# A change to a kernel

A Trainium2 kernel in raw Bass. Each change is traced through the code before it is run; then its result is given, and at the end why.

## The inputs

From the reference program:

~~~python
D_MODEL = 1024
BATCH = 1
SEQ = 512
DEPTH = 2
CHUNK = 64
Q_BLOCK = 128
EPS = 1e-6
ML_HEADS = 4
ML_HD = 256
ML_W = ML_HEADS * ML_HD
ML_CONV = 4
GLA_HEADS = 4
GLA_DK = 64
GLA_DV = 128
GLA_WK = GLA_HEADS * GLA_DK
GLA_W = GLA_HEADS * GLA_DV
GLA_RANK = 16
GLA_TAU = 16.0
DSA_HEADS = 4
DSA_HD = 128
DSA_W = DSA_HEADS * DSA_HD
IDX_HEADS = 8
IDX_DIM = 64
TOPK_MAX = 256
REL_BUCKETS = 32
REL_MAX_DIST = 128
D_MIX = ML_W + GLA_W + DSA_W
COLUMN_LAYOUT = (
    ('ml_q', ML_W), ('ml_k', ML_W), ('ml_v', ML_W), ('ml_o', ML_W), ('ml_z', ML_W),
    ('ml_i', ML_HEADS), ('ml_f', ML_HEADS),
    ('gla_q', GLA_WK), ('gla_k', GLA_WK), ('gla_v', GLA_W), ('gla_a', GLA_RANK), ('gla_r', GLA_W),
    ('dsa_q', DSA_W), ('dsa_k', DSA_W), ('dsa_v', DSA_W), ('dsa_z', DSA_W),
    ('idx_q', IDX_HEADS * IDX_DIM), ('idx_k', IDX_DIM), ('idx_w', IDX_HEADS),
)
N_IN = sum(width for _, width in COLUMN_LAYOUT)
DEPTH_2 = 1
RWKV_HEAD_DIM = 64
DECAY_LORA = 64
N_DIR = 2
def setup_inputs(seed=0):
    out = dict(first_inputs(seed))
    for name, value in second_inputs(seed + 1).items():
        if name != "x":
            out[name + "_2"] = value
    return out
def setup_inputs(seed=0):
    import zlib
    import numpy as np
    out = dict(_drawn_inputs(seed))
    spreads = {}
    factors = {'ml_conv_b': 6.492,
     'ml_b_i': 64.0,
     'ml_norm_g': 3.843,
     'gla_b_a': 8.0,
     'gla_norm_g': 6.122,
     'dsa_q_g': 8.0,
     'dsa_k_g': 8.0,
     'rel_bias': 5.349,
     'rwkv_w2_2': 22.35,
     'rwkv_a2_2': 8.0,
     'rwkv_k_k_2': 16.924,
     'rwkv_k_a_2': 3.056,
     'rwkv_ln_w_2': 15.224,
     'rwkv_ln_b_2': 64.0,
     'da_lq2_2': 3.403,
     'da_lk2_2': 6.97,
     'da_subln_w_2': 12.445,
     'norm_ple_2': 200.0,
     'da_lq1_2': 3.726,
     'da_lk1_2': 3.182,
     'norm_ffn_2': 3.507,
     'rwkv_r_k_2': 3.645}
    for name, (base, spread) in spreads.items():
        noise = np.random.default_rng([zlib.crc32(name.encode()), seed]).standard_normal(out[name].shape)
        drawn = base * np.exp(spread * noise) if base else spread * noise
        out[name] = jnp.asarray(drawn.astype(out[name].dtype))
    for name, factor in factors.items():
        out[name] = (out[name] * factor).astype(out[name].dtype)
    return out
~~~

## The kernel

This version passes the check below. Parts that the changes do not touch are left out, as marked.

~~~python
from contextlib import ExitStack, contextmanager
import math
import concourse.bass as bass
from concourse import mybir
F32 = mybir.dt.float32
F32R = mybir.dt.float32r
ALU = mybir.AluOpType
ACT = mybir.ActivationFunctionType
AX_X = mybir.AxisListType.X
P = 128
S = 512
T = S // P
# ... lines 13 to 26 left out
ML_H, ML_T = 4, 8
# ... lines 28 to 60 left out
        self.eng, self.sem, self.n = eng, sem, 0
    def op(self, ins):
        self.n += 1
        ins.then_inc(self.sem, 1)
# ... lines 65 to 81 left out
class Side:
    def __init__(self, names, tensor=None, scalar=None, vector=None):
        self.names, self.tensor, self.scalar, self.vector = names, tensor, scalar, vector
# ... lines 85 to 92 left out
    return Side([n for side in sides for n in side.names], run(0), run(1), run(2))
def turns(n):
    for _ in range(n):
        yield
# ... lines 97 to 103 left out
def product_stage(nc, m, weights, units, splits=(), all_first=False, side=None, banks=NB, norm=None, begun=None, begun_split=NSPLIT, ahead=(), late=(), held=(), stores=(), scaled=None, arrive=(), arrivals=None, constants=()):
# ... lines 105 to 113 left out
    bank, before, last_in = [], [], {}
# ... lines 115 to 131 left out
    side = side or Side([], *[(lambda eng, sem: iter(())) for _ in range(3)])
    loads = norm or ()
    with stage(nc, *side.names, *(arrivals.names if arrivals else ()), "loaded", "xn_ready", "mm_ready", "tile_free", "granule_used", "act_evac", "dve_evac", "dve_own", "high_ready", "low_ready", "x_high", "late", "stored",
# ... lines 135 to 220 left out
        def _(act):
            def high(g):
                if g >= loaded:
                    act.wait_ge(sem[f"raw{raw_of(g)}_loaded"], loads_of(g))
                act.activation(m.wh[:, split_of(g), :], m.raw[:, raw_of(g), :], ACT.Copy).then_inc(sem["high_ready"], 1)
# ... lines 226 to 234 left out
            for n, (x, h, l) in enumerate(splits[0:4] if scaled else ()):
                act.wait_ge(sem["xn_ready"], n + 1)
                act.activation(h, x, ACT.Copy).then_inc(sem["x_high"], 1)
# ... lines 238 to 241 left out
            for n, (x, h, l) in enumerate(splits):
# ... lines 243 to 246 left out
                act.activation(h, x, ACT.Copy).then_inc(sem["x_high"], 1)
# ... lines 248 to 265 left out
        def _(pool):
            for dst, value in constants:
                pool.memset(dst, value).then_inc(sem["constants_set"], 1)
            for g in range(split, to_split):
# ... lines 270 to 272 left out
                for part in (slice(0, GRAN // 2), slice(GRAN // 2, GRAN)):
                    pool.tensor_tensor(m.wl[:, split_of(g), part], m.raw[:, raw_of(g), part], m.wh[:, split_of(g), part].bitcast(F32),
                                       ALU.subtract).then_inc(sem["low_ready"], 1)
        @block.vector
        def _(dve):
# ... lines 278 to 282 left out
            if scaled:
                by, rstd, program = scaled
                lead = program(dve, sem)
                for n, (x, h, l) in enumerate(splits):
# ... lines 287 to 290 left out
                    if n:
                        x, h, l = splits[n - 1]
                        dve.wait_ge(sem["x_high"], n)
                        dve.tensor_tensor(l, x, h.bitcast(F32), ALU.subtract).then_inc(sem["x_low"], 1)
# ... lines 295 to 297 left out
                dve.tensor_tensor(l, x, h.bitcast(F32), ALU.subtract).then_inc(sem["x_low"], 1)
                for _ in lead:
                    pass
            for n, (x, h, l) in enumerate(() if scaled else splits):
                dve.wait_ge(sem["x_high"], n + 1)
                dve.tensor_tensor(l, x, h.bitcast(F32), ALU.subtract).then_inc(sem["x_low"], 1)
# ... lines 304 to 331 left out
def copy_to(dst, scale=None):
# ... lines 333 to 349 left out
def head_norms(nc, m, items, width, post, rs, eps=None):
    with stage(nc, "sq_ready", "sum_ready", "log_ready", "rstd_ready", "tile_done", "dve_own") as (block, sem):
        g = len(items[0])
        @block.scalar
        def _(act):
# ... lines 355 to 359 left out
            for i in range(len(items)):
                act.wait_ge(sem["sum_ready"], i + 1)
                act.activation(rs[:, i, :], m.ps[:, i % 8, :], ACT.Ln, bias=m.eps if eps is None else eps, scale=1.0 / width).then_inc(sem["log_ready"], 1)
            act.wait_ge(sem["log_ready"], len(items))
            for i in range(len(items)):
                act.activation(rs[:, i, :], rs[:, i, :], ACT.Exp, scale=-0.5).then_inc(sem["rstd_ready"], 1)
# ... lines 366 to 379 left out
def norm_side(m, name, items, width, post, squares, rs, bank, starts, ready, order):
    sq, total, log, rstd, own_n = (f"{name}_{n}" for n in ("sq", "sum", "log", "rstd", "own"))
# ... lines 382 to 394 left out
    def scalar(act, sem):
        turn = 0
        for i in range(len(items) + 1):
# ... lines 398 to 407 left out
            if i:
                act.wait_ge(sem[total], i)
                act.activation(rs[i - 1], m.ps[:, bank, :], ACT.Ln, bias=m.eps, scale=1.0 / width).then_inc(sem[log], 1)
# ... lines 411 to 414 left out
        for n, i in enumerate(order):
            if n and n % 4 == 0:
                yield
            act.activation(rs[i], rs[i], ACT.Exp, scale=-0.5).then_inc(sem[rstd], 1)
    def vector(dve, sem):
        own = Chain(dve, sem[own_n])
        yield from turns(starts[-1] + 3)
        for n, i in enumerate(order):
            if n and n % 4 == 0:
                yield
            dve.wait_ge(sem[rstd], n + 1)
# ... lines 426 to 430 left out
def split_side(name, items):
    high, low = f"{name}_high", f"{name}_low"
    def scalar(act, sem):
        turn = 0
        for turn_at, ready, x, h, l in items:
# ... lines 436 to 440 left out
            act.activation(h, x, ACT.Copy).then_inc(sem[high], 1)
        yield
    def vector(dve, sem):
        turn = 0
        for n, (turn_at, ready, x, h, l) in enumerate(items):
# ... lines 446 to 449 left out
            dve.tensor_tensor(l, x, h.bitcast(F32), ALU.subtract).then_inc(sem[low], 1)
        yield
    return Side([high, low], lambda pe, sem: iter(()), scalar, vector)
def arrival_sides(m, name, bank, gain, xn, squares):
    done, high, low, sq, added, total, log, rstd = (f"{name}_{n}" for n in ("xn", "high", "low", "sq", "added", "sum", "log", "rstd"))
    pairs = KD // 2
    def lead_scalar(act, sem):
# ... lines 457 to 459 left out
        def to_high(k):
            act.wait_ge(sem[done], k + 1)
            act.activation(m.x.high(k), xn[:, k, :], ACT.Copy).then_inc(sem[high], 1)
# ... lines 463 to 475 left out
    def lead_vector(dve, sem):
# ... lines 477 to 481 left out
        for k in range(KD):
# ... lines 483 to 485 left out
            dve.tensor_tensor(m.x.low(k), xn[:, k, :], m.x.high(k).bitcast(F32), ALU.subtract).then_inc(sem[low], 1)
# ... lines 487 to 497 left out
    def scalar(act, sem):
# ... lines 499 to 502 left out
        act.activation(m.tmp[:, 1, :], m.tmp[:, 0, :], ACT.Exp, scale=-0.5).then_inc(sem[rstd], 1)
    nothing = lambda eng, sem: iter(())
    return Side([], nothing, lead_scalar, lead_vector), Side([done, high, low, sq, added, total, log, rstd], tensor, scalar, nothing)
def renormalise_side(m, name, gain, xn, at, inner, jobs):
    done, high, low = (f"{name}_{n}" for n in ("again", "again_high", "again_low"))
    def scalar(act, sem):
        yield from turns(at + 3)
        for k in range(KD):
# ... lines 511 to 517 left out
            act.activation(m.x.high(k), xn[:, k, :], ACT.Copy).then_inc(sem[high], 1)
        yield
    def vector(dve, sem):
# ... lines 521 to 528 left out
        for k in range(KD):
# ... lines 530 to 532 left out
            dve.tensor_tensor(m.x.low(k), xn[:, k, :], m.x.high(k).bitcast(F32), ALU.subtract).then_inc(sem[low], 1)
        yield
    return Side([done, high, low], lambda pe, sem: iter(()), scalar, vector)
def scaled_side(m, name, bank, ends, counts, gain, xn, keep=None, loads=0):
    sq, taken, pair, total, log, rstd, done, high, low = (f"{name}_{n}" for n in ("sq", "taken", "pair", "sum", "log", "rstd", "xn", "high", "low"))
# ... lines 538 to 543 left out
    def scalar(act, sem):
        turn = 0
        for u in range(pairs):
# ... lines 547 to 554 left out
            for k in range(2 * u, 2 * u + 2):
                act.wait_ge(sem[done], k + 1)
                act.activation(m.x.high(k), xn[:, k % 4, :], ACT.Copy).then_inc(sem[high], 1)
# ... lines 558 to 561 left out
        act.activation(m.tmp[:, 1, :] if keep is None else keep, m.tmp[:, 0, :], ACT.Exp, scale=-0.5).then_inc(sem[rstd], 1)
        yield
    def vector(dve, sem):
        turn = 0
        for u in range(pairs):
# ... lines 567 to 584 left out
            for k in range(2 * u, 2 * u + 2):
                dve.wait_ge(sem[high], k + 1)
                dve.tensor_tensor(m.x.low(k), xn[:, k % 4, :], m.x.high(k).bitcast(F32), ALU.subtract).then_inc(sem[low], 1)
        yield
        dve.wait_ge(sem[rstd], 1)
# ... lines 590 to 593 left out
def embed_side(m, bank, ends, counts, act_jobs, gain, dst):
# ... lines 595 to 604 left out
    def scalar(act, sem):
# ... lines 606 to 622 left out
        act.activation(m.rs[:, 2, :], m.tmp[:, 0, :], ACT.Exp, scale=-0.5).then_inc(sem["fin_rstd"], 1)
        yield
    def vector(dve, sem):
        own = Chain(dve, sem["embed_own"])
# ... lines 627 to 649 left out
        for k in range(KD):
            dve.scalar_tensor_tensor(out=dst[:, k, :], in0=m.xT[:, k, :], scalar=gain[:, k:k + 1], in1=m.rs[:, 2, :],
                                     op0=ALU.mult, op1=ALU.mult).then_inc(sem["final"], 1)
        yield
    return Side(["fin_taken", "fin_sq", "fin_sum", "fin_log", "fin_rstd", "sigmoid_ready", "embedded", "embed_own", "final"],
                tensor, scalar, vector)
def conv_silu(m, i):
    cw, cb = m.c1("conv_w", 64), m.c1("conv_b", 16)
# ... lines 658 to 669 left out
def distance_bias_side(m, banks, vec, loads):
    bucket, rel, flip, halves = m.bias_bucket, m.bias_rel, m.bias_flip, m.rs[0:4, 1:3, 0:320]
    def tensor(pe, sem):
# ... lines 673 to 676 left out
        ins.then_inc(sem["vec_ready"], 1)
# ... lines 678 to 680 left out
        for h in range(DSA_H):
            if h >= 2:
                pe.wait_ge(sem["flipped"], h - 1)
            pe.matmul(m.ps[:, banks[h % 2], :], flip, m.bias_toep[:, h, :], start=True, stop=True).then_inc(sem["flip_ready"], 1)
            if h == 1:
                yield from turns(2)
# ... lines 687 to 692 stand in the diff
            act.activation(halves[:, a, :], m.ps[0:4, banks[a], 0:320], ACT.Copy).then_inc(sem["vec_copied"], 1)
        yield from turns(15)
        for h in range(DSA_H):
            act.wait_ge(sem["flip_ready"], h + 1)
            act.activation(m.bias_toep[:, h, :], m.ps[:, banks[h % 2], :], ACT.Copy).then_inc(sem["flipped"], 1)
            if h == 1:
                yield
        yield
    flat = vec.rearrange("h a n -> (h a n)")
    bounce = [(6, ("vec_copied", 2), vec, halves)]
# ... lines 703 to 709 stand in the diff
    zf, ab, lf, F, u, G = mlstm_rows(m)
    em = ab
    def vector(dve, sem):
        own = Chain(dve, sem["gates_dve"])
# ... lines 714 to 717 left out
        own.op(dve.tensor_scalar(zf, m.gate_f, m.c1("b_f", 1)[0:ML_H, :], None, ALU.add))
# ... lines 719 to 722 left out
        own.op(dve.scalar_tensor_tensor(out=lf, in0=zf, scalar=0.0, in1=lf, op0=ALU.min, op1=ALU.subtract))
        own.wait()
        own.op(dve.tensor_tensor_scan(F, m.all_ones[0:ML_H, :], lf, 0.0, ALU.mult, ALU.add))
        own.wait()
        yield
        own.op(dve.scalar_tensor_tensor(out=u, in0=m.gate_i, scalar=m.c1("b_i", 1)[0:ML_H, :], in1=F,
                                        op0=ALU.add, op1=ALU.subtract))
        own.wait()
        own.op(dve.tensor_tensor_scan(G, m.all_ones[0:ML_H, :], u, 0.0, ALU.mult, ALU.max))
# ... lines 732 to 737 stand in the diff
        own = Chain(act, sem["gates_act"])
        yield from turns(7)
        act.wait_ge(sem["z_ready"], 1)
        own.op(act.activation(lf, ab, ACT.Exp, scale=-1.0))
        own.wait()
# ... lines 743 to 748 stand in the diff
            act.wait_ge(sem["dve_evac"], dve_base + i + 1)
            own.op(act.activation(m.ml_qk[:, i, :], m.ml_qk[:, i, :], ACT.Silu))
            if i % 2:
                yield
                yield
    def tensor(pe, sem):
# ... lines 755 to 757 left out
        for j in range(T):
            last = pe.matmul(m.ps[:, bank, j * ML_H:(j + 1) * ML_H], u[:, j * P:(j + 1) * P], m.ident[0:ML_H, 0:ML_H],
                             start=True, stop=True)
        last.then_inc(sem["u_turned"], 1)
    return Side(["gates_dve", "gates_act", "z_ready", "log_ready", "u_ready", "u_turned"], tensor, scalar, vector)
def mlstm_last(m, bank, start):
    den, em, scale = m.ps[0:ML_H, 5, :], m.rows[0:ML_H, 1, :], m.rs[0:ML_H, 2, :]
    def vector(dve, sem):
        own = Chain(dve, sem["last_own"])
        own.op(dve.scalar_tensor_tensor(out=scale, in0=den, scalar=-1.0, in1=em, op0=ALU.mult, op1=ALU.max))
# ... lines 768 to 778 left out
    return Side(["last_own", "den_ready"], tensor, lambda act, sem: iter(()), vector)
def mlstm_side(m, after, act_jobs, dve_jobs, flips=0):
    q, k, v = m.ml_q, m.ml_k, m.ml_v
    zf, ab, lf, F, u, G = mlstm_rows(m)
    sbank, rbank = (6, 1, 2), (7, 0)
    steps = [(h, j) for h in range(ML_H) for j in range(T)]
    def tensor(pe, sem):
# ... lines 786 to 789 left out
                pe.wait_ge(sem["ml_w_ready"], n - 2)
            for kk in range(2):
                last = pe.matmul(m.ps[:, sbank[n % 3], 0:S - j * P], k[:, 2 * h + kk, j * P:(j + 1) * P],
                                 q[:, 2 * h + kk, j * P:S], start=(kk == 0), stop=(kk == 1))
            last.then_inc(sem["ml_qk_ready"], 1)
# ... lines 795 to 810 stand in the diff
        if flips:
            pe.wait_ge(sem["flipped"], flips)
        scores(1)
        for n, (h, j) in enumerate(steps):
            if n + 2 < len(steps):
                scores(n + 2)
            if j == 1 and h + 1 < ML_H:
                head_rows(h + 1)
            pe.wait_ge(sem["ml_w_ready"], n + 1)
            w = m.tmp[:, 2 + n % 2, 0:S - j * P]
# ... lines 821 to 827 stand in the diff
                sums(h - 1)
        sums(ML_H - 1)
    def scalar(act, sem):
        yield from turns(after)
        def numerators(h):
            act.wait_ge(sem["ml_num_done"], T * (h + 1))
            act.activation(m.yT[:, 2 * h:2 * h + 2, :], m.ps[:, 3:5, :], ACT.Copy).then_inc(sem["ml_num_copied"], 1)
        for n, (h, j) in enumerate(steps):
            act.wait_ge(sem["ml_arg_ready"], n + 1)
            a = m.tmp[:, n % 2, 0:S - j * P]
            act.activation(a, a, ACT.Exp, scale=-1.0).then_inc(sem["ml_exp_ready"], 1)
            if h and j == 0:
                numerators(h - 1)
        numerators(ML_H - 1)
    def vector(dve, sem):
        yield from turns(after)
        own = Chain(dve, sem["ml_dve_own"])
        def arguments(n):
            h, j = steps[n]
            if j == 0:
                dve.wait_ge(sem["ml_rows_ready"], h + 1)
            a = m.tmp[:, n % 2, 0:S - j * P]
            if n >= 2:
# ... lines 851 to 858 stand in the diff
        for n, (h, j) in enumerate(steps):
            if n + 1 < len(steps):
                arguments(n + 1)
            a = m.tmp[:, n % 2, 0:S - j * P]
# ... lines 863 to 874 left out
            if j:
                total = m.rs[:, h % 2, (j - 1) * P:S - P]
# ... lines 877 to 885 left out
    return Side(["ml_rows_ready", "ml_qk_ready", "ml_arg_ready", "ml_exp_ready", "ml_w_ready", "ml_num_done", "ml_sum_ready", "ml_sum_used",
                 "ml_num_copied", "ml_dve_own"], tensor, scalar, vector)
def mlstm_norm(m, bank, start):
    gn = m.c1("ml_norm", 8)
    rstd = m.rs[0:ML_H, 2, :]
    def tensor(pe, sem):
# ... lines 892 to 908 stand in the diff
        for h in range(ML_H):
            act.wait_ge(sem["dve_evac"], 2 * h + 2)
            if h:
                act.wait_ge(sem["ml_sum"], h)
            for e in range(2):
                act.activation(m.ml_squares[:, e, :], m.yT[:, 2 * h + e, :], ACT.Square).then_inc(sem["ml_sq"], 1)
            yield from turns(2)
# ... lines 916 to 929 stand in the diff
                x, g = m.yT[:, 2 * h + e, :], gn[:, 2 * h + e:2 * h + e + 1]
                ins = dve.scalar_tensor_tensor(out=x, in0=x, scalar=g, in1=m.ps[:, bank, :], op0=ALU.mult, op1=ALU.mult)
# ... lines 932 to 938 stand in the diff
    ktok, attn, state = m.gla_ktok, m.gla_attn, m.gla_state
    A, B = (m.ps[:, b, :] for b in banks[0:2])
    o = [m.ps[:, b, :] for b in banks[2:6]]
    AB = (A, B)
    gn = m.c1("gla_norm", 4)
    def tensor(pe, sem):
# ... lines 945 to 951 stand in the diff
            pe.wait_ge(sem["scaled"], 2 * i + 2)
            for t in range(T):
                ins = pe.transpose(AB[i][:, t * P:(t + 1) * P], k[:, i, t * P:(t + 1) * P], m.ident)
            ins.then_inc(sem["gla_tr_ready"], 1)
# ... lines 956 to 1003 left out
        for h in range(GLA_H):
# ... lines 1005 to 1009 left out
            pe.matmul(AB[h % 2], m.ones, z[:, h % 2, :] if h < 2 else ek[:, h % 2, :], start=True, stop=True).then_inc(sem["gla_sum"], 1)
    def vector(dve, sem):
        own = Chain(dve, sem["gla_dve"])
# ... lines 1013 to 1064 left out
    def scalar(act, sem):
        own = Chain(act, sem["gla_act"])
# ... lines 1067 to 1074 left out
        for i in range(2):
            act.wait_ge(sem["gla_cum_ready"], i + 1)
            act.activation(ek[:, i, :], eq[:, i, :], ACT.Exp, scale=-1.0 / 16).then_inc(sem["gla_exp_ready"], 1)
            act.wait_ge(sem["gla_exp_ready"], 2 * i + 1)
            act.activation(eq[:, i, :], eq[:, i, :], ACT.Exp, scale=1.0 / 16).then_inc(sem["gla_exp_ready"], 1)
        yield
        for i in range(2):
            act.wait_ge(sem["gla_tr_ready"], i + 1)
            act.activation(ktok[:, i, :], AB[i], ACT.Copy).then_inc(sem["copied"], 1)
# ... lines 1084 to 1088 left out
        for h in range(GLA_H):
# ... lines 1090 to 1092 left out
            act.activation(m.gla_rs[:, h, :], AB[h % 2], ACT.Ln, bias=m.eps, scale=1.0 / 128).then_inc(sem["gla_log"], 1)
        yield
        act.wait_ge(sem["gla_log"], GLA_H)
        for h in range(GLA_H):
            act.activation(m.gla_rs[:, h, :], m.gla_rs[:, h, :], ACT.Exp, scale=-0.5).then_inc(sem["gla_rstd"], 1)
# ... lines 1098 to 1109 left out
        own.op(dve.scalar_tensor_tensor(out=x, in0=x, scalar=(qg if i < DSA_H else kg), in1=rstd, op0=ALU.mult, op1=ALU.mult))
# ... lines 1111 to 1146 left out
        own = Chain(dve, sem["idx_own"])
# ... lines 1148 to 1172 left out
def topk_side(m):
    off = m.dsa_off
    def vector(dve, sem):
        own = Chain(dve, sem["topk_own"])
# ... lines 1177 to 1194 left out
    return Side(["topk_own"], lambda pe, sem: iter(()), lambda act, sem: iter(()), vector)
def dsa_side(m, banks):
    q, k, v, off = m.dsa_q, m.dsa_k, m.dsa_v, m.dsa_off
    sbank, tbank, obank = (m.ps[:, b, :] for b in banks)
    scale = 128 ** -0.5
# ... lines 1200 to 1233 left out
        own = Chain(dve, sem["dsa_own"])
# ... lines 1235 to 1267 left out
    def scalar(act, sem):
        for g in range(N + 3):
# ... lines 1270 to 1279 left out
            if 0 <= n:
# ... lines 1281 to 1285 left out
                act.activation(m.probT[:, 0:t + 1, t * P:(t + 1) * P], src, ACT.Copy).then_inc(sem["tr_copied"], 1)
# ... lines 1287 to 1303 left out
        own.op(dve.scalar_tensor_tensor(out=o[:, 1:S], in0=ps[:, 0:S - 1], scalar=mp[:, i:i + 1], in1=o[:, 1:S],
                                        op0=ALU.mult, op1=ALU.add))
# ... lines 1306 to 1309 left out
def rwkv_keys_side(m, banks, base=0):
# ... lines 1311 to 1315 left out
    def vector(dve, sem):
        own = Chain(dve, sem["keys_own"])
        yield from turns(3)
        for d, (sg, a, cum, ex, ex_in, ex_neg) in enumerate(temps):
# ... lines 1320 to 1322 left out
            if d == 0:
                dve.tensor_tensor(ex, cum, sg, ALU.subtract).then_inc(sem["first_ex_ready"], 1)
# ... lines 1325 to 1368 left out
    def scalar(act, sem):
# ... lines 1370 to 1387 left out
        for i in range(4):
            act.activation(m.tmp[:, i, :], m.tmp[:, i, :], ACT.Exp, scale=-0.5, bias=m.ten_ln2).then_inc(sem["inv_ready"], 1)
        yield
        for d, (sg, a, cum, ex, ex_in, ex_neg) in enumerate(temps):
            act.wait_ge(sem["first_ex_ready"], d + 1)
            act.activation(ex_in, cum, ACT.Exp, scale=-RATE).then_inc(sem["first_exp_ready"], 1)
            act.activation(ex_neg, cum, ACT.Exp, scale=RATE).then_inc(sem["first_exp_ready"], 1)
            act.activation(ex, ex, ACT.Exp, scale=-RATE).then_inc(sem["first_exp_ready"], 1)
            yield
        yield from turns(1)
        for t in range(T):
            act.wait_ge(sem["values_turned"], t + 1)
            act.activation(m.rw_vtok[:, t, :], m.ps[:, banks[t], :], ACT.Copy).then_inc(sem["values_done"], 1)
# ... lines 1401 to 1436 left out
        self.d, self.bank = d, 4 * d
# ... lines 1438 to 1485 left out
def rwkv_stage(nc, m, ahead):
# ... lines 1487 to 1494 left out
    with stage(nc, "dve_own", "pool_own", "lora_ready", "turn_ready", "sig_ready", "gs_ready", "s_ready", "yi_ready", "yi_taken",
# ... lines 1496 to 1710 left out
        def _(act):
# ... lines 1712 to 1716 left out
            def exponentials(i, w):
                act.wait_ge(sem[f"ex_ready{w.d}"], i)
                act.activation(w.ex_in, w.cum, ACT.Exp, scale=-RATE).then_inc(sem[f"exp_ready{w.d}"], 1)
                act.activation(w.ex_neg, w.cum, ACT.Exp, scale=RATE).then_inc(sem[f"exp_ready{w.d}"], 1)
                act.activation(w.sg, w.ex, ACT.Exp, scale=-RATE).then_inc(sem[f"exp_ready{w.d}"], 1)
            def turned(i, n):
# ... lines 1723 to 1730 left out
                act.activation(dst, src, ACT.Copy).then_inc(sem[f"tok_ready{w.d}"], 1)
            def keyed_values(i, w):
# ... lines 1733 to 1735 left out
                act.activation(dst, src, ACT.Copy).then_inc(sem[f"bv_copied{w.d}"], 1)
# ... lines 1737 to 1751 left out
            def ahead_high(part):
                act.wait_ge(sem["ahead0_loaded"], 16)
                act.activation(m.wh[:, AHEAD_AT % NSPLIT, part], m.raw[:, AHEAD_AT % NRAW, part], ACT.Copy).then_inc(sem["high_ready"], 1)
            for i in range(PER):
# ... lines 1756 to 1761 left out
                for n in range(1, LAST + 1):
                    for w in ways:
                        act.wait_ge(sem[f"xt_ready{w.d}"], (LAST + 1) * i + n)
                        act.activation(w.MT, m.ps[:, w.bank + 3, :], ACT.Copy).then_inc(sem[f"mt_ready{w.d}"], 1)
# ... lines 1766 to 1771 left out
                for w in ways:
# ... lines 1773 to 1775 left out
                    if i + 1 < PER:
                        g = w.g.rearrange("q (p n) -> q p n", p=2)
                        act.activation(g, m.ps[:, w.bank + 2:w.bank + 4, 256:S], ACT.Copy).then_inc(sem[f"g_copied{w.d}"], 1)
# ... lines 1779 to 1782 left out
                act.activation(y, m.ps[:, 0:2, 0:256].rearrange("q p (t n) -> q p t n", n=64), ACT.Copy).then_inc(sem["y_taken0"], 1)
                for w in ways:
                    if w.d:
                        act.wait_ge(sem["y_taken1"], i + 1)
                    if i + 1 < PER:
                        h = w.h.rearrange("q (p n) -> q p n", p=2)
                        act.activation(h, m.ps[:, w.bank:w.bank + 2, 256:S], ACT.Copy).then_inc(sem[f"h_copied{w.d}"], 1)
            ahead_high(slice(0, S))
        @block.gpsimd
        def _(pool):
# ... lines 1793 to 1803 left out
            def sums(i, w):
                pool.wait_ge(sem[f"scan_ready{w.d}"], i)
                if w.d == 0:
                    pool.tensor_tensor(w.sg, w.cum, w.sg, ALU.subtract).then_inc(sem["ex_ready0"], 1)
# ... lines 1808 to 1844 left out
            for n, part in enumerate((slice(S, GRAN), slice(0, S))):
                pool.wait_ge(sem["high_ready"], n + 1)
                pool.tensor_tensor(m.wl[:, AHEAD_AT % NSPLIT, part], m.raw[:, AHEAD_AT % NRAW, part], m.wh[:, AHEAD_AT % NSPLIT, part].bitcast(F32),
                                   ALU.subtract).then_inc(sem["low_ready"], 1)
        @block.vector
        def _(dve):
            own = Chain(dve, sem["dve_own"])
            eye = every(m.eye64)
# ... lines 1853 to 1906 left out
            for i in range(PER):
                for w in ways:
# ... lines 1909 to 1912 left out
                    dve.tensor_tensor(ch(w.M), eye, ch(w.M), ALU.subtract).then_inc(sem[f"m_ready{w.d}"], 1)
                for n in range(1, LAST + 1):
# ... lines 1915 to 1919 left out
                    for w in ways:
                        if n < LAST:
                            dve.wait_ge(sem[f"x_ready{w.d}"], (LAST - 1) * i + n)
                            dve.wait_ge(sem[f"m_ready{w.d}"], LAST * i + n)
                            dve.tensor_tensor(by_turns(w.M), by_turns(w.M), two_banks(m, w), ALU.subtract).then_inc(sem[f"m_ready{w.d}"], 1)
                        else:
                            dve.wait_ge(sem[f"xt_ready{w.d}"], (LAST + 1) * (i + 1))
                            dve.wait_ge(sem[f"mt_ready{w.d}"], (LAST + 1) * i + n)
                            dve.tensor_tensor(w.MT, w.MT, m.ps[:, w.bank + 3, :], ALU.subtract).then_inc(sem[f"mt_ready{w.d}"], 1)
# ... lines 1929 to 1951 left out
def rwkv_finish_side(m, bank):
# ... lines 1953 to 2001 left out
    def scalar(act, sem):
# ... lines 2003 to 2013 left out
        for i in range(4):
            act.activation(m.tmp[:, i, :], m.tmp[:, i, :], ACT.Exp, scale=-0.5).then_inc(sem["y_rstd"], 1)
        yield
    def vector(dve, sem):
        own = Chain(dve, sem["finish_own"])
# ... lines 2019 to 2060 left out
    return Side(["gs_ready", "s_ready", "yi_ready", "yi_taken", "mean_ready", "d_ready", "y_sq", "var_ready", "var_log", "y_rstd",
                 "rk_ready", "bonus_ready", "bonus_taken", "gate_in", "gate_ready", "rw_done", "finish_own"], tensor, scalar, lambda dve, sem: iter(())), vector
LAMBDA0 = 0.8 - 0.6 * math.exp(0.0)
ROPE_AT, DIFF_AT = 8, 11
def diff_side(m, banks, qk_jobs):
    q, k, v = m.da_q, m.da_k, m.da_v
    scale = 64 ** -0.5
# ... lines 2068 to 2122 left out
    def scalar(act, sem):
        yield from turns(ROPE_AT + 1)
        act.wait_ge(sem["lam_sum"], 1)
        act.activation(m.cols[:, 10:12], tbank[:, 0:2], ACT.Exp).then_inc(sem["lam_exp"], 1)
        yield from turns(DIFF_AT - ROPE_AT - 1)
        for g in range(END):
# ... lines 2129 to 2137 left out
            if 0 <= n < N:
# ... lines 2139 to 2142 left out
                act.activation(m.probT[:, :, t * P:(t + 1) * P], by_tile(tbank), ACT.Copy).then_inc(sem["tr_copied"], 1)
# ... lines 2144 to 2149 left out
            if n >= 0 and steps[n][1] == T - 1:
# ... lines 2151 to 2154 left out
                act.activation(m.da_rstd[h], m.da_rstd[h], ACT.Exp, scale=-0.5).then_inc(sem["head_rstd"], 1)
            yield
    def vector(dve, sem):
        own = Chain(dve, sem["diff_own"])
# ... lines 2159 to 2179 left out
        def low(h):
            dve.tensor_tensor(m.da_parts.low(h), m.da_y[:, h, :], m.da_parts.high(h).bitcast(F32),
                              ALU.subtract).then_inc(sem["da_parts"], 1)
        for g in range(END):
# ... lines 2184 to 2219 left out
            if g == N - 1:
                for i in range(4):
                    dve.tensor_tensor(m.rw_parts.low(i), m.rw_y[:, i, :], m.rw_parts.high(i).bitcast(F32),
                                      ALU.subtract).then_inc(sem["rw_parts"], 1)
# ... lines 2224 to 2237 left out
    return Side(["perm_ready", "turned", "lam_in", "lam_sum", "lam_exp", "diff_own", "qk_ready", "neg_ready", "exp_ready",
# ... lines 2239 to 2242 left out
def build(nc, w_first, w_second, small1, small2, consts, rel, xT, pT, vec_scratch, out, tap=None):
    m = Memory()
    STAGES[0] = 0
    with ExitStack() as ctx:
        def sb(name, shape):
            return ctx.enter_context(nc.sbuf_tensor(name, shape, F32))
        m.xT = sb("xT_sb", [P, KD, S])
        at = nc.sbuf_base
        work = sb("work", [P, WORK, S])
        def parts(name, first, tiles):
            t = nc.alloc_sbuf_tensor_at(name, [P, tiles, S], F32R, offset=at + first * S * 4)
            return t
        def parts_at(name, offset, tiles):
            return nc.alloc_sbuf_tensor_at(name, [P, tiles, S], F32R, offset=offset)
# ... lines 2257 to 2262 left out
        arena_at = nc.sbuf_base
        arena = sb("arena", [P, ARENA, S])
        m.arena = arena
        bh = nc.alloc_sbuf_tensor_at("arena_parts", [P, ARENA, S], F32R, offset=arena_at)
        def into(tiles, dst):
            return [(tiles[:, k, :], dst.high(k), dst.low(k)) for k in range(tiles.shape[1])]
        tmp_at = nc.sbuf_base
        m.tmp = sb("tmp", [P, 4, S])
# ... lines 2271 to 2280 stand in the diff
        m.c2 = lambda n, w: small[:, C2[n]:C2[n] + w]
        m.ident, m.ones, m.halves, m.causal = (base[:, n * P:(n + 1) * P] for n in range(4))
# ... lines 2283 to 2289 stand in the diff
        m.ml_qk = arena[:, 0:16, :]
        m.ml_q, m.ml_k = arena[:, 0:8, :], arena[:, 8:16, :]
        m.ml_v = arena[:, 16:24, :].rearrange("p (t a) n -> p t (a n)", a=2)
        m.rows = arena[:, 38:44, :]
        m.gate_i, m.gate_f = arena[0:ML_H, 44, :], arena[0:ML_H, 45, :]
        m.u_tok = m.cols[:, 0:16]
        m.ml_squares = arena[:, 28:30, :]
        m.gate_rows = m.pick[32:64, :]
# ... lines 2298 to 2335 left out
        m.rw_states = rs[:, 0:2, :].rearrange("p a n -> p (a n)")
# ... lines 2337 to 2379 left out
        def second_and_next(layer, begun, after, weights_after, gain, xn, loads, side_after, keep=None, ahead=()):
# ... lines 2381 to 2432 left out
        bias_in = [(base[:, 0:P], consts[:, 0:P]), (base[:, 2 * P:5 * P], consts[:, 2 * P:5 * P]),
                   (base[:, 5 * P:5 * P + 2 * S], consts[:, CC["reset"]:CC["reset"] + 2 * S]),
                   (m.bias_bucket, consts[0:32, CC["bucket"]:CC["bucket"] + 640].rearrange("p (a n) -> p a n", a=2)),
                   (m.bias_rel, rel), (m.bias_flip, consts[:, CC["flip"]:CC["flip"] + P])]
# ... lines 2437 to 2443 stand in the diff
        product_stage(nc, m, weights, units, side=together(first_sum, again, distances, first_sides(constants_in=len(bias_in)),
                                    mlstm_side(m, granules(units), count(units, "act"), count(units, "dve"), flips=DSA_H)), banks=4, ahead=second_weights(0)[:NRAW],
                      norm=[small_in[0][1]], arrive=[small_in[0][0]] + [(m.xT[:, k, :], xT[k, :, :]) for k in range(KD)] + ones, arrivals=arrivals, constants=scalars,
                      late=[(3, ("low_ready", 2), *load) for load in bias_in] + bounce)
        begun = len(weights)
        for layer in range(DEPTH - 1):
            units, weights = first_products(layer + 1)
            begun = second_and_next(layer, begun, units, weights, m.c1("norm_g", 8), m.normed, small_in[layer + 1], first_sides,
# ... lines 2452 to 2466 left out
        def gated_add(f):
            total, g = m.da_gates[:, f, :], m.da_gates[:, 8 + f, :]
            def go(e, ps, own):
# ... lines 2470 to 2475 left out
                return e.tensor_tensor(m.merged.low(f), total, m.merged.high(f).bitcast(F32), ALU.subtract)
            return dict(dve=go)
        cols = features(m.x, lambda i: arena[:, i, :], 8, copy_to) + tokens(m.x, m.da_v, 1)
# ... lines 2479 to 2493 left out
        rstd = m.tmp[:, 1, :]
# ... lines 2495 to 2539 left out
def lay_out(inputs):
# ... lines 2541 to 2563 left out
    for layer in range(DEPTH):
# ... lines 2565 to 2582 left out
        def put(dst, table, name, x):
            x = np.asarray(x).reshape(-1, P).T
            dst[:, table[name]:table[name] + x.shape[1]] = x
# ... lines 2586 to 2610 left out
    s2 = np.zeros((P, N2), f32)
    for name, key in (("norm_mix", "norm_mix_2"), ("mu_prev", "shift_mu_prev_2"), ("mu_next", "shift_mu_next_2"),
# ... lines 2613 to 2615 left out
        put(s2, C2, name, a[key][0])
    put(s2, C2, "norm_final", a["norm_final_2"])
# ... lines 2618 to 2623 left out
    return {
        "w_first": np.stack(first), "w_second": np.stack(second), "small1": np.stack(small1), "small2": s2,
        "consts": constants(), "rel": np.ascontiguousarray(a["rel_bias"]),
        "xT": np.ascontiguousarray(a["x"][0].T.reshape(KD, P, S)),
        "pT": np.ascontiguousarray(a["p_2"][0, 0].T.reshape(2, P, S)),
    }
def constants():
    import numpy as np
    c = np.zeros((P, NC), np.float32)
    p, x = np.arange(P)[:, None], np.arange(P)[None, :]
    same = (p // CHUNK) == (x // CHUNK)
    def put(name, v):
        c[0:v.shape[0], CC[name]:CC[name] + v.shape[1]] = v
    put("ident", p == x)
    put("flip", p == P - 1 - x)
    put("ones", np.ones((P, P)))
    put("halves", same)
    put("causal", p <= x)
    put("chunk_incl_f", same & (p <= x))
    row, col = np.arange(P)[:, None] % CHUNK, np.arange(CHUNK)[None, :]
    for name, mask in (("cincl_f", row <= col), ("cincl_b", row >= col), ("cstrict_f", row < col), ("cstrict_b", row > col)):
        put(name, mask)
    def levels(s, l):
        return np.concatenate([((s // (2 * b)) == (l // (2 * b))) & ((s // b) + 1 == (l // b)) for b in (1, 2, 4, 8, 16, 32)], 1)
    put("clevel_f", levels(row, col))
# ... lines 2649 to 2655 stand in the diff
    large = 8 + (np.log(nf / np.float32(8)) / np.float32(math.log(16)) * np.float32(8)).astype(np.int32)
    bucket = np.where(rel > 0, 16, 0) + np.where(n < 8, n, np.minimum(large, 15))
    put("bucket", np.arange(32)[:, None] == bucket[None, :])
    inv = np.float32(500000.0) ** (-np.arange(0, 16, 2, dtype=np.float32) / np.float32(16))
    ang = (np.arange(S, dtype=np.float32)[:, None] * inv[None, :]).T
    cos, sin, perm = np.ones((P, S)), np.zeros((P, S)), np.zeros((P, P))
    for half in range(2):
        for j in range(8):
            lo, hi = 64 * half + j, 64 * half + 8 + j
            cos[lo] = cos[hi] = np.cos(ang[j])
            sin[lo], sin[hi] = -np.sin(ang[j]), np.sin(ang[j])
            perm[hi, lo] = perm[lo, hi] = 1.0
    put("rope_cos", cos)
    put("rope_sin", sin)
    put("rope_perm", perm)
    return c
def kernel(**inputs):
    import numpy as np
# ... lines 2674 to 2678 left out
    vec = nc.dram_tensor("distance_bias", (DSA_H, 2, 320), F32, kind="Internal").ap()
# ... lines 2680 to 2682 left out
    got = np.asarray(r.results[0]["outT"])
    return np.ascontiguousarray(got.reshape(D, S).T).reshape(1, S, D)
~~~

## The check

Each version is built for the chip and then run in the instruction-level simulator with its race detector on. The run must end, and the outputs must be finite and agree with the reference within bounds. A version can fail by a data race, a semaphore race, a deadlock, NaN or inf, wrong values, a read of memory that it has not written, or a refusal by the build. The simulator fills memory that was never written with NaN and refuses most reads of bytes that still belong to an earlier tile.

## Change 1, to the kernel above

~~~diff
--- before.py
+++ after.py
@@ -687,6 +687,7 @@
     def scalar(act, sem):
         yield
         act.wait_ge(sem["late"], 16 * loads)
+        act.activation(m.spread_pick, m.pick, ACT.Copy).then_inc(sem["picked"], 1)
         yield from turns(3)
         act.wait_ge(sem["vec_ready"], 1)
         for a in range(2):
@@ -703,7 +704,7 @@
     for h in range(DSA_H):
         src = bass.AP(tensor=flat.tensor, offset=flat.offset + h * 640, ap=[[1, P], [1, S]])
         bounce.append((9, ("late", 16 * (loads + 1)), m.bias_toep[:, h, :], src))
-    return Side(["vec_ready", "vec_copied", "flip_ready", "flipped"], tensor, scalar, lambda dve, sem: iter(())), bounce
+    return Side(["vec_ready", "vec_copied", "flip_ready", "flipped", "picked"], tensor, scalar, lambda dve, sem: iter(())), bounce
 def mlstm_rows(m):
     return (m.rows[0:ML_H, n, :] for n in range(6))
 def mlstm_gates(m, bank, jobs_before_qk, dve_base=0):
@@ -732,6 +733,8 @@
         own.wait()
         dve.tensor_tensor(em, F, G, ALU.add).then_inc(sem["u_ready"], 1)
         yield from turns(3)
+        dve.wait_ge(sem["gates_act"], 2)
+        own.op(dve.tensor_tensor(m.spread_rows[32:32 + ML_H, :], G, m.spread_rows[0:ML_H, :].bitcast(F32), ALU.subtract))
         dve.wait_ge(sem["u_turned"], 1)
         own.op(dve.tensor_copy(m.u_tok, m.ps[:, bank, 0:T * ML_H]))
     def scalar(act, sem):
@@ -743,6 +746,7 @@
         act.activation(lf, lf, ACT.Ln, bias=1.0).then_inc(sem["log_ready"], 1)
         yield from turns(4)
         act.wait_ge(sem["u_ready"], 1)
+        own.op(act.activation(m.spread_rows[0:ML_H, :], G, ACT.Copy))
         own.op(act.activation(em, em, ACT.Exp, scale=-1.0))
         yield from turns(2)
         for i in range(16):
@@ -795,16 +799,18 @@
         def head_rows(h):
             if h >= 2:
                 pe.wait_ge(sem["ml_arg_ready"], T * (h - 1))
-            pe.matmul(m.ps[:, rbank[h % 2], :], m.pick[0:ML_H, h * P:(h + 1) * P], G, start=True, stop=True).then_inc(sem["ml_rows_ready"], 1)
+            pe.matmul(m.ps[:, rbank[h % 2], :], m.spread_pick[:, h * P:(h + 1) * P], m.spread_rows, start=True, stop=True).then_inc(sem["ml_rows_ready"], 1)
         def sums(h):
             pe.wait_ge(sem["ml_sum_ready"], h + 1)
-            pe.matmul(m.ps[0:ML_H, 5, P:S], m.one_column[:, 3 - h:7 - h], m.rs[:, h % 2, 0:S - P], start=False,
+            pe.matmul(m.ps[:, 5, P:S], m.one_column[:, 3 - h:P + 3 - h], m.rs[:, h % 2, 0:S - P], start=False,
                       stop=(h == ML_H - 1)).then_inc(sem["ml_sum_used"], 1)
         pe.wait_ge(sem["u_ready"], 1)
-        pe.wait_ge(sem["gates_dve"], 7)
+        pe.wait_ge(sem["gates_dve"], 8)
         pe.wait_ge(sem["relu_ready"], (T - 1) * IDX_H)
+        if flips:
+            pe.wait_ge(sem["picked"], 1)
         head_rows(0)
-        pe.wait_ge(sem["gates_act"], 18)
+        pe.wait_ge(sem["gates_act"], 19)
         scores(0)
         pe.wait_ge(sem["act_evac"], act_jobs)
         pe.wait_ge(sem["dve_evac"], dve_jobs)
@@ -821,7 +827,7 @@
             if h and j == 0:
                 pe.wait_ge(sem["ml_num_copied"], h)
             if j == 0:
-                pe.matmul(m.ps[0:ML_H, 5, 0:P], m.one_column[:, 3 - h:7 - h], w[:, 0:P], start=(h == 0), stop=False)
+                pe.matmul(m.ps[:, 5, 0:P], m.one_column[:, 3 - h:P + 3 - h], w[:, 0:P], start=(h == 0), stop=False)
             pe.matmul(m.ps[:, 3, j * P:S], v[:, j, h * 256:h * 256 + P], w, start=(j == 0), stop=(j == T - 1))
             pe.matmul(m.ps[:, 4, j * P:S], v[:, j, h * 256 + P:h * 256 + 256], w, start=(j == 0), stop=(j == T - 1)).then_inc(sem["ml_num_done"], 1)
             if h and j == 1:
@@ -851,8 +857,8 @@
                 dve.wait_ge(sem["ml_w_ready"], n - 1)
             dve.tensor_scalar(a, m.ps[:, rbank[h % 2], j * P:S], m.u_tok[:, j * ML_H + h:j * ML_H + h + 1], 0.0,
                               ALU.subtract, ALU.max).then_inc(sem["ml_arg_ready"], 1)
-        dve.wait_ge(sem["gates_dve"], 7)
-        dve.wait_ge(sem["gates_act"], 18)
+        dve.wait_ge(sem["gates_dve"], 8)
+        dve.wait_ge(sem["gates_act"], 19)
         if flips:
             dve.wait_ge(sem["flipped"], flips)
         arguments(0)
@@ -892,17 +898,15 @@
         yield from turns(2 * start + 3)
         pe.wait_ge(sem["qk_log"], 2 * DSA_H)
         for h in range(ML_H):
-            for e in range(2):
-                pe.wait_ge(sem["ml_sq"], 2 * h + e + 1)
-                ins = pe.matmul(m.ps[0:ML_H, bank, :], m.one_column[:, 3 - h:7 - h], m.ml_squares[:, e, :],
-                                start=(h + e == 0), stop=(h + e == ML_H))
-            ins.then_inc(sem["ml_sum"], 1)
+            pe.wait_ge(sem["ml_pair"], h + 1)
+            pe.matmul(m.ps[:, bank, :], m.one_column[:, 3 - h:P + 3 - h], m.ml_squares[:, 0, :],
+                      start=(h == 0), stop=(h == ML_H - 1)).then_inc(sem["ml_sum"], 1)
             yield from turns(4)
         for h in range(ML_H):
-            pe.wait_ge(sem["ml_rstd"], 1)
+            pe.wait_ge(sem["ml_low"], 1)
             if h:
                 pe.wait_ge(sem["ml_spread_read"], h)
-            pe.matmul(m.ps[:, bank, :], m.pick[0:ML_H, h * P:(h + 1) * P], rstd, start=True, stop=True).then_inc(sem["ml_spread"], 1)
+            pe.matmul(m.ps[:, bank, :], m.spread_pick[:, h * P:(h + 1) * P], m.spread_rows, start=True, stop=True).then_inc(sem["ml_spread"], 1)
             yield from turns(2)
     def scalar(act, sem):
         yield from turns(start)
@@ -916,14 +920,21 @@
         act.wait_ge(sem["ml_total"], 1)
         act.activation(rstd, rstd, ACT.Ln).then_inc(sem["ml_log"], 1)
         act.wait_ge(sem["ml_log"], 1)
+        act.activation(m.spread_rows[0:ML_H, :], rstd, ACT.Exp, scale=-0.5).then_inc(sem["ml_rstd"], 1)
         act.activation(rstd, rstd, ACT.Exp, scale=-0.5).then_inc(sem["ml_rstd"], 1)
     def vector(dve, sem):
-        yield from turns(start + 2 * ML_H)
+        yield from turns(start)
+        for h in range(ML_H):
+            dve.wait_ge(sem["ml_sq"], 2 * h + 2)
+            dve.tensor_tensor(m.ml_squares[:, 0, :], m.ml_squares[:, 0, :], m.ml_squares[:, 1, :], ALU.add).then_inc(sem["ml_pair"], 1)
+            yield from turns(2)
         dve.wait_ge(sem["den_ready"], 1)
         dve.wait_ge(sem["ml_sum"], ML_H)
         dve.scalar_tensor_tensor(out=rstd, in0=m.ps[0:ML_H, bank, :], scalar=1.0 / 256, in1=rstd, op0=ALU.mult,
                                  op1=ALU.add).then_inc(sem["ml_total"], 1)
         yield from turns(2)
+        dve.wait_ge(sem["ml_rstd"], 2)
+        dve.tensor_tensor(m.spread_rows[32:32 + ML_H, :], rstd, m.spread_rows[0:ML_H, :].bitcast(F32), ALU.subtract).then_inc(sem["ml_low"], 1)
         for h in range(ML_H):
             dve.wait_ge(sem["ml_spread"], h + 1)
             for e in range(2):
@@ -932,7 +943,7 @@
             ins.then_inc(sem["ml_spread_read"], 1)
             yield
         dve.wait_ge(sem["ml_spread_read"], ML_H)
-    return Side(["ml_sq", "ml_sum", "ml_total", "ml_log", "ml_rstd", "ml_spread", "ml_spread_read"], tensor, scalar, vector)
+    return Side(["ml_sq", "ml_pair", "ml_sum", "ml_total", "ml_low", "ml_log", "ml_rstd", "ml_spread", "ml_spread_read"], tensor, scalar, vector)
 def gla_side(m, banks, qkv_jobs, act_jobs):
     q, k, v = m.gla_q, m.gla_k, m.gla_v
     eq, ek, z = m.gla_w[:, 0:2, :], m.gla_w[:, 2:4, :], m.gla_w[:, 4:6, :]
@@ -945,7 +956,7 @@
         pe.wait_ge(sem["o_taken"], DSA_H)
         pe.wait_ge(sem["ml_spread_read"], ML_H)
         for i in range(2):
-            ins = pe.matmul(AB[i], m.c1("w_a", 256)[32:64, i * P:(i + 1) * P], m.gate_rows, start=True, stop=True)
+            ins = pe.matmul(AB[i], m.c1("w_a", 256)[:, i * P:(i + 1) * P], m.pick, start=True, stop=True)
         ins.then_inc(sem["gla_z_ready"], 1)
         yield from turns(7)
         for i in range(2):
@@ -2271,10 +2282,13 @@
         rs_at = nc.sbuf_base
         rs = sb("rs", [P, 3, S])
         m.rs = rs
+        spread = ctx.enter_context(nc.sbuf_tensor("spread", [P, 2, S], F32R))
+        m.spread_rows, m.spread_pick = spread[:, 0, :], spread[:, 1, :]
         m.cols = sb("cols", [P, 32])
         base = sb("base", [P, 5 * P + 2 * S])
         small = sb("small", [P, max(N1, N2)])
         scal = sb("scal", [P, 4])
+        m.one_column = sb("one_column", [P, P + 3])
         m.eps, m.gn_eps, m.sub_eps, m.ten_ln2 = (scal[:, n:n + 1] for n in range(4))
         m.ps = ctx.enter_context(nc.psum_tensor("ps", [P, 8, S], F32))
         m.c1 = lambda n, w: small[:, C1[n]:C1[n] + w]
@@ -2283,7 +2297,6 @@
         m.chunk_incl_f = base[:, 4 * P:5 * P]
         m.reset, m.pick = (base[:, 5 * P + n * S:5 * P + (n + 1) * S] for n in range(2))
         m.all_ones = rs[:, 0, :]
-        m.one_column = m.cols[:, 24:31]
         m.normed = arena[:, 8:16, :]
         m.yT = arena[:, 30:46, :]
         m.bias_toep = arena[:, 46:50, :]
@@ -2437,7 +2450,7 @@
         distances, bounce = distance_bias_side(m, (4, 5), vec_scratch, len(bias_in))
         ones = [(m.ones, consts[:, P:2 * P])]
         scalars = [(m.eps, EPS), (m.gn_eps, 64e-5), (m.sub_eps, 1e-5), (m.ten_ln2, 10 * math.log(2.0))]
-        scalars += [(m.one_column[:, n:n + 1], float(n == 3)) for n in range(7)]
+        scalars += [(m.one_column[:, 0:3], 0.0), (m.one_column[:, 3:4], 1.0), (m.one_column[:, 4:P + 3], 0.0), (m.spread_rows.bitcast(F32), 0.0)]
         units, weights = first_products(0)
         arrivals, first_sum = arrival_sides(m, "next", 7, m.c1("norm_g", 8), m.normed, arena[:, 0:8, :])
         again = renormalise_side(m, "next", m.c1("norm_g", 8), m.normed, 0, 2, 4)
@@ -2649,7 +2662,7 @@
     put("clevel_b", levels(col, row))
     put("reset", np.tile((np.arange(S) % CHUNK != 0)[None, :], (P, 1)))
     put("eye64", np.tile((np.arange(P)[:, None] % 64) == np.arange(64)[None, :], (1, 1)))
-    put("pick", np.repeat(np.eye(4), P, axis=1))
+    put("pick", np.repeat(np.tile(np.eye(4), (9, 1)) * ((np.arange(36) % 32) < 4)[:, None], P, axis=1))
     rel = np.arange(640) - 511
     n = np.abs(rel)
     nf = np.maximum(n, 1).astype(np.float32)
~~~

### Trace

1. The diff in order.
- `distance_bias_side`: ACT copies `m.pick` to `m.spread_pick`, adding semaphore `picked`.
- `mlstm_gates`: ACT copies G to `spread_rows[0:4]`; DVE writes the residue to `spread_rows[32:36]`.
- `mlstm_side`: `head_rows` contracts 128 rows in F32R. The sums write all partitions of bank 5. Waits move from 7 to 8 and from 18 to 19.
- `mlstm_norm`: DVE adds each pair of squares (`ml_pair`), and high and low rows of rstd are made (`ml_low`).
- `gla_side`: the contraction widens from rows 32:64 to 0:128.
- `build`: new `spread` [P,2,S] F32R and `one_column` [P,131]; the memsets change.
- `constants`: `pick` grows to 36 rows.

2. The selector table. `np.tile(np.eye(4), (9, 1))` has 36 rows, masked by `(np.arange(36) % 32) < 4`, so rows 0:4 and 32:36 survive. After `np.repeat`, columns h*128 to h*128+127 are one in rows h and 32+h. `put` uses `v.shape[0]`, so 36 rows are stored and rows 36:128 stay zero. The product is row h plus row 32+h, which is high plus low. For h=3 these are rows 3 and 35. The values are right.

3. Who writes `spread_pick`? ACT does, after `wait_ge(sem["late"], 16 * loads)`. The six loads of `bias_in` include reset and pick through `base[:, 5 * P:5 * P + 2 * S]`. With `flips=DSA_H`, PE waits `picked` 1 before `head_rows(0)`. The later layer reuses the separate buffer. Can an evacuation to `gate_rows = m.pick[32:64, :]` overtake the copy? That evacuation already had to follow the load. Its engine and wait stand in left-out lines. Whichever engine does it, the ordering cannot be seen. This remains open.

4. Who writes the rest of `spread_rows`? The pool memset covers all 128 partitions and both signed results are zero there. ACT's copy of G comes many turns later, behind product work that passes through pool and PE. The memset count goes from 4+7=11 to 4+4=8. No printed line waits on a literal 11, and the count consumer is left out. The bitcast changes only the view, and zero needs no rounding.

5. Gate counts. ACT's Exp makes `gates_act` 1, the G copy 2, the em Exp 3, and sixteen Silus 19. DVE waits for 2, exactly the G copy. On DVE the residue takes the seventh count and `u_tok` the eighth, matching the new wait of 8. `u_ready` follows G, so ACT reads finished rows. Both DVE inputs start at partition 0 and only the output starts at 32. The Trainium skill's vector page makes the quadrant hazard depend on two SBUF inputs in different quadrants, so the hang clause is not met. Does DVE waiting for ACT close a cycle? The wait just before ACT's copy is for `u_ready`, which DVE gave three turns earlier.

6. The column trick. `one_column` has its one at column 3. The slice `3 - h : P + 3 - h` is 3:131 for h=0 and 0:128 for h=3; output row r picks column 3-h+r, nonzero at r=h. All memset pieces cover 0:3, 3:4 and 4:131. Bank 5 gets `start=True` once, at h=0, j=0, over all four quadrants. The skill's PSUM page clears bits for the whole bank on the written quadrants, so columns 128:512 overwrite at first and accumulate later. Other output rows add zero. PE's `flipped` wait still stands before this group, covering the earlier user of bank 5.

7. Norm squares. For h=0 ACT writes tiles 0 and 1, making `ml_sq` 2. DVE waits 2, adds in place, and makes `ml_pair` 1. PE waits 1 and makes `ml_sum` 1. ACT waits `ml_sum` 1 before h=1, so neither square tile is overwritten early. The last trip uses `ml_sq` 8, `ml_pair` 4, `ml_sum` 4. Start is h=0 and stop is h=3. DVE's stay at turn start+2h depends on ACT's `dve_evac` 2h+2, hence on the call's start, which is left out.

8. Norm high and low. ACT's first Exp reads rstd into `spread_rows[0:4]`, and the second works in place, giving `ml_rstd` 2. DVE waits 2, so both are complete, then makes `ml_low`. PE waits `ml_low` before reading. Overwriting bank contents is safe because `ml_low` follows `ml_total`, which read the bank. The earlier G rows were consumed by `head_rows(3)` before `den_ready` work.

9. Can the new PE wait lock? DVE reaches the residue at turn start+8+2 = start+10. PE reaches its first spread at 2*start+3+16 = 2*start+19, about half a turn before DVE's turn start+10 if PE has two turns per DVE turn. Formerly it needed the DVE work at start+8 only. A cycle would close if DVE had to evacuate a unit before turn start+10 whose matmuls come after PE's stop. The loops of `product_stage`, which place those side steps, are left out, and which engine evacuates that unit is not printed. The margin shrank clearly, but no printed line completes the cycle.

10. GLA. `m.pick` is fully written: the load fills every partition, and the gate evacuation fills its rows. Rows 0:4 now contain ones, so `w_a` rows 0:4 must be zero, as must rows of the table outside 32:64. The filling of small1 is in left-out `lay_out` lines. The same holds for rows 32:64, which were contracted already. A finite wrong sum would follow only from other contents there.

11. Space. New bytes per partition are 4096 for `spread` and 524 for `one_column`; the total cannot be formed.

12. Weighing. Counts, slices, accumulation flags and high/low arithmetic all close. The riskiest new access is DVE's residue into `spread_rows[32:36]` read by PE, closed by `pe.wait_ge(sem["ml_low"], 1)`. What stays open includes that wait's turn margin, the gate-row write against the pick copy, and the contents of `w_a`. The printed lines carry none of these to a failure, so a pass is expected, with a deadlock at the spread as the leading alternative.

Verdict before the run: it passes the check (chance of passing: 66 in 100).

### Result

The version passed the check. It also gave the right result on a Trainium2 chip.

## Why change 1 passed

A near version read memory that it had not written, or went out of bounds:

~~~text
RuntimeError: Attempt to read data for sbuf tensor spread_parts_54 (id: 17) accessed memory that's potentially conflicting with
  - spread (line 2259, 
~~~

From that version to this one:

~~~diff
--- before.py
+++ after.py
@@ -2283,7 +2283,5 @@
         rs = sb("rs", [P, 3, S])
         m.rs = rs
-        spread_at = nc.sbuf_base
-        m.spread = sb("spread", [P, 2, S])
-        spread = nc.alloc_sbuf_tensor_at("spread_parts", [P, 2, S], F32R, offset=spread_at)
+        spread = ctx.enter_context(nc.sbuf_tensor("spread", [P, 2, S], F32R))
         m.spread_rows, m.spread_pick = spread[:, 0, :], spread[:, 1, :]
         m.cols = sb("cols", [P, 32])
@@ -2453,5 +2451,5 @@
         ones = [(m.ones, consts[:, P:2 * P])]
         scalars = [(m.eps, EPS), (m.gn_eps, 64e-5), (m.sub_eps, 1e-5), (m.ten_ln2, 10 * math.log(2.0))]
-        scalars += [(m.one_column[:, 0:3], 0.0), (m.one_column[:, 3:4], 1.0), (m.one_column[:, 4:P + 3], 0.0), (m.spread[:, 0, :], 0.0)]
+        scalars += [(m.one_column[:, 0:3], 0.0), (m.one_column[:, 3:4], 1.0), (m.one_column[:, 4:P + 3], 0.0), (m.spread_rows.bitcast(F32), 0.0)]
         units, weights = first_products(0)
         arrivals, first_sum = arrival_sides(m, "next", 7, m.c1("norm_g", 8), m.normed, arena[:, 0:8, :])
~~~

The change makes `head_rows` and the second product of `mlstm_norm` contract all 128 rows of `m.spread_rows`. Compute writes fill only rows 0:4 and 32:36, so the rest must come from the memset. That memset writes the F32R tensor itself, through `(m.spread_rows.bitcast(F32), 0.0)`. The new allocation, `spread = ctx.enter_context(nc.sbuf_tensor("spread", [P, 2, S], F32R))`, makes the memset, both row writes and the matmul read use one tensor.

The near version allocated an F32 `spread`, laid an F32R `spread_parts` over the same bytes, and zeroed `m.spread[:, 0, :]`. Its message names a read of `spread_parts_54` that conflicts with `spread`. The refused access is likely the matmul of `head_rows(0)`, the first read of all rows; the message does not print the pair. The rule comes from the message: such a read through one tensor is refused where the bytes still belong to an overlapping tensor. `spread_pick` escaped it, because ACT writes all of it through the F32R view.

The arithmetic holds too: `pick` selects rows h and 32+h, high plus residue, and the residue write waits for `gates_act` 2 or `ml_rstd` 2. The near version on a chip: not run.

The trace in hindsight. Step 4 decides it: the memset covers all 128 partitions and "The bitcast changes only the view". It does not say that one tensor must own these bytes, and step 12 names the residue write as riskiest instead.

Step 10 is false in part. "as must rows of the table outside 32:64": `pick` is zero in rows 4:32 and 64:128, so there `w_a` need only be finite; only rows 0:4 must be zero. "Rows 0:4 now contain ones": they already did, and are newly contracted.

Steps 3, 4, 7, 9, 10 and 11 rest partly on left-out lines: the gate-row write, the memset-count consumer, the start turn, unit placement, `w_a` contents and the space total. The simulator pass settles these for the check, and the chip result was right.

To carry over. When a matmul's contraction is widened over a buffer that is only partly computed, check that the zero fill of the remaining rows goes through the same tensor that the matmul reads, not through another tensor laid over the same bytes.
